# Gate-matrix matmuls of the gate stage in split float32r: high and low gate weights, new one-hot buffers and semaphores on four engines

A Trainium2 kernel in raw Bass, reviewed for correctness before it was run.

## The reference

~~~python
import jax, jax.numpy as jnp
from jax import lax
import numpy as np
D_MODEL = 1024
BATCH = 1
SEQ = 512
DEPTH = 1
DEC_BATCH = 8
DEC_SEQ = 1
PAST_LEN = 4096
PAGE_SIZE = 128
MIX = D_MODEL
RET_WIDTH = MIX // 2
RET_HEADS = 4
RET_DK = RET_WIDTH // RET_HEADS
RET_DV = RET_WIDTH // RET_HEADS
RET_CHUNK = 128
CONV_WIDTH = MIX - RET_WIDTH
CONV_K = 3
IN_COLS = 4 * RET_WIDTH + 3 * CONV_WIDTH
ROPE_BASE = 10000.0
PEER_HEADS = 8
PEER_NKEYS = 128
PEER_NEXPERTS = PEER_NKEYS * PEER_NKEYS
PEER_DKEY = 256
PEER_HALF = PEER_DKEY // 2
PEER_TOPK = 16
PEER_BLOCK = 128
N_MOD = 6
EPS = 1e-6
kernel_name = "hybrid_retention_shortconv_peer_step"
def rms_norm(x, g):
    xf = x.astype(jnp.float32)
    y = xf * lax.rsqrt(jnp.mean(xf * xf, axis=-1, keepdims=True) + EPS)
    return (y * g.astype(jnp.float32)).astype(x.dtype)
def modulate(x, shift, scale):
    return x * (1 + scale[:, None, :]) + shift[:, None, :]
def rotary(x, pos):
    half = x.shape[-1] // 2
    freqs = ROPE_BASE ** (-jnp.arange(half, dtype=jnp.float32) / half)
    ang = pos.astype(jnp.float32)[:, None] * freqs[None, :]
    cos = jnp.cos(ang)[None, :, None, :]
    sin = jnp.sin(ang)[None, :, None, :]
    x1, x2 = x[..., :half], x[..., half:]
    return jnp.concatenate([x1 * cos - x2 * sin, x1 * sin + x2 * cos], axis=-1)
def retention_log_decay():
    return jnp.log(1.0 - 2.0 ** (-5.0 - jnp.arange(RET_HEADS, dtype=jnp.float32)))
def retention_chunk(q, k, v, S0):
    L = q.shape[1]
    lg = retention_log_decay()
    idx = jnp.arange(L, dtype=jnp.float32)
    rel = idx[:, None] - idx[None, :]
    decay = jnp.where(rel[None] >= 0, jnp.exp(lg[:, None, None] * jnp.maximum(rel, 0.0)[None]), 0.0)
    scores = jnp.einsum('blhd,bmhd->bhlm', q, k) * decay[None]
    inner = jnp.einsum('bhlm,bmhe->blhe', scores, v)
    cross_decay = jnp.exp(lg[None, :] * (idx[:, None] + 1.0))
    cross = jnp.einsum('blhd,bhde->blhe', q, S0) * cross_decay[None, :, :, None]
    k_decay = jnp.exp(lg[None, :] * (L - 1.0 - idx[:, None]))
    S_new = jnp.exp(lg * L)[None, :, None, None] * S0 + jnp.einsum(
        'blhd,blhe->bhde', k * k_decay[None, :, :, None], v)
    return inner + cross, S_new
def retention_scan(q, k, v, S0):
    B, S, H, _ = q.shape
    C = RET_CHUNK if S % RET_CHUNK == 0 else S
    n = S // C
    def to_chunks(a):
        return a.reshape(B, n, C, H, a.shape[-1]).transpose(1, 0, 2, 3, 4)
    def step(Sc, blk):
        qc, kc, vc = blk
        o, Sn = retention_chunk(qc, kc, vc, Sc)
        return Sn, o
    S_fin, o = lax.scan(step, S0, (to_chunks(q), to_chunks(k), to_chunks(v)))
    o = o.transpose(1, 0, 2, 3, 4).reshape(B, S, H, v.shape[-1])
    return o, S_fin
def retention_group(q, k, v, g, S0, pos):
    B, S, _ = q.shape
    qf = rotary(q.astype(jnp.float32).reshape(B, S, RET_HEADS, RET_DK), pos)
    kf = rotary(k.astype(jnp.float32).reshape(B, S, RET_HEADS, RET_DK), pos) * (RET_DK ** -0.5)
    vf = v.astype(jnp.float32).reshape(B, S, RET_HEADS, RET_DV)
    o, S_new = retention_scan(qf, kf, vf, S0.astype(jnp.float32))
    mu = jnp.mean(o, axis=-1, keepdims=True)
    var = jnp.mean(jnp.square(o - mu), axis=-1, keepdims=True)
    o = ((o - mu) * lax.rsqrt(var + EPS)).reshape(B, S, RET_WIDTH)
    out = (jax.nn.silu(g.astype(jnp.float32)) * o).astype(q.dtype)
    return out, S_new
def short_conv_group(bg, cg, xv, conv_w, conv_b, buf):
    S = xv.shape[1]
    u = cg * xv
    ext = jnp.concatenate([buf.astype(u.dtype), u], axis=1)
    y = conv_b[None, None, :]
    for j in range(CONV_K):
        y = y + ext[:, j:j + S, :] * conv_w[j][None, None, :]
    return bg * y, ext[:, -(CONV_K - 1):, :]
def peer_ffn(h, w_q, sub_keys, u_tab, v_tab):
    B, S, D = h.shape
    t = h.reshape(B * S, D)
    T = t.shape[0]
    n_blocks = -(-T // PEER_BLOCK)
    pad = n_blocks * PEER_BLOCK - T
    t = jnp.pad(t, ((0, pad), (0, 0))).reshape(n_blocks, PEER_BLOCK, D)
    keys_f = sub_keys.astype(jnp.float32)
    def block(xb):
        P = xb.shape[0]
        q = jnp.einsum('pd,dk->pk', xb, w_q).astype(jnp.float32).reshape(P, PEER_HEADS, 2, PEER_HALF)
        s = jnp.einsum('phcd,hcnd->phcn', q, keys_f)
        s1, i1 = lax.top_k(s[:, :, 0], PEER_TOPK)
        s2, i2 = lax.top_k(s[:, :, 1], PEER_TOPK)
        cand = (s1[..., :, None] + s2[..., None, :]).reshape(P, PEER_HEADS, PEER_TOPK * PEER_TOPK)
        cidx = (i1[..., :, None] * PEER_NKEYS + i2[..., None, :]).reshape(P, PEER_HEADS, PEER_TOPK * PEER_TOPK)
        top_s, top_pos = lax.top_k(cand, PEER_TOPK)
        eidx = jnp.take_along_axis(cidx, top_pos, axis=-1).reshape(P, PEER_HEADS * PEER_TOPK)
        gate = jax.nn.softmax(top_s, axis=-1).reshape(P, PEER_HEADS * PEER_TOPK)
        u = u_tab[eidx]
        a = jax.nn.gelu(jnp.einsum('pd,ped->pe', xb, u))
        coef = gate.astype(xb.dtype) * a
        return jnp.einsum('pe,ped->pd', coef, v_tab[eidx])
    out = lax.map(block, t)
    return out.reshape(n_blocks * PEER_BLOCK, D)[:T].reshape(B, S, D)
def layer(x, c, pos, S0, buf, w_ada, b_ada, g_pre1, g_post1, g_pre2, g_post2,
          w_in, w_out, conv_w, conv_b, w_q, sub_keys, u_tab, v_tab):
    mod = jnp.einsum('bd,de->be', jax.nn.silu(c), w_ada) + b_ada[None, :]
    sh1, sc1, gt1, sh2, sc2, gt2 = jnp.split(mod, N_MOD, axis=-1)
    h = modulate(rms_norm(x, g_pre1), sh1, sc1)
    proj = jnp.einsum('bsd,dc->bsc', h, w_in)
    cuts = [RET_WIDTH, 2 * RET_WIDTH, 3 * RET_WIDTH, 4 * RET_WIDTH,
            4 * RET_WIDTH + CONV_WIDTH, 4 * RET_WIDTH + 2 * CONV_WIDTH]
    q, k, v, g, bg, cg, xv = jnp.split(proj, cuts, axis=-1)
    r_out, S_new = retention_group(q, k, v, g, S0, pos)
    c_out, buf_new = short_conv_group(bg, cg, xv, conv_w, conv_b, buf)
    m = jnp.einsum('bsc,cd->bsd', jnp.concatenate([r_out, c_out], axis=-1), w_out)
    x = x + gt1[:, None, :] * rms_norm(m, g_post1)
    h = modulate(rms_norm(x, g_pre2), sh2, sc2)
    f = peer_ffn(h, w_q, sub_keys, u_tab, v_tab)
    x = x + gt2[:, None, :] * rms_norm(f, g_post2)
    return x, S_new, buf_new
def setup_inputs(seed: int = 0) -> dict:
    key = jax.random.key(seed)
    ks = jax.random.split(key, 24)
    f32 = jnp.float32
    nrm = lambda k, shape, s: jax.random.normal(k, shape, f32) * s
    D = D_MODEL
    return {
        "x_prompt": nrm(ks[0], (BATCH, SEQ, D), 1.0),
        "x_sample": nrm(ks[1], (DEC_BATCH, DEC_SEQ, D), 1.0),
        "c_prompt": nrm(ks[2], (BATCH, D), 1.0),
        "c_sample": nrm(ks[3], (DEC_BATCH, D), 1.0),
        "state_ret": nrm(ks[4], (DEPTH, DEC_BATCH, RET_HEADS, RET_DK, RET_DV), 0.5),
        "cache_conv": nrm(ks[5], (DEPTH, DEC_BATCH, CONV_K - 1, CONV_WIDTH), 1.0),
        "w_ada": nrm(ks[6], (DEPTH, D, N_MOD * D), 0.5 * D ** -0.5),
        "b_ada": nrm(ks[7], (DEPTH, N_MOD * D), 0.01),
        "g_pre1": 1.0 + nrm(ks[8], (DEPTH, D), 0.05),
        "g_post1": 1.0 + nrm(ks[9], (DEPTH, D), 0.05),
        "g_pre2": 1.0 + nrm(ks[10], (DEPTH, D), 0.05),
        "g_post2": 1.0 + nrm(ks[11], (DEPTH, D), 0.05),
        "w_in": nrm(ks[12], (DEPTH, D, IN_COLS), D ** -0.5),
        "w_out": nrm(ks[13], (DEPTH, MIX, D), MIX ** -0.5),
        "conv_w": nrm(ks[14], (DEPTH, CONV_K, CONV_WIDTH), CONV_K ** -0.5),
        "conv_b": nrm(ks[15], (DEPTH, CONV_WIDTH), 0.01),
        "w_q": nrm(ks[16], (DEPTH, D, PEER_HEADS * PEER_DKEY), D ** -0.5),
        "sub_keys": nrm(ks[17], (DEPTH, PEER_HEADS, 2, PEER_NKEYS, PEER_HALF), PEER_HALF ** -0.5),
        "u_tab": nrm(ks[18], (DEPTH, PEER_NEXPERTS, D), D ** -0.5),
        "v_tab": nrm(ks[19], (DEPTH, PEER_NEXPERTS, D), PEER_HEADS ** -0.5),
    }
def reference(x_prompt, x_sample, c_prompt, c_sample, state_ret, cache_conv,
              w_ada, b_ada, g_pre1, g_post1, g_pre2, g_post2,
              w_in, w_out, conv_w, conv_b, w_q, sub_keys, u_tab, v_tab):
    pos_p = jnp.arange(SEQ, dtype=jnp.int32)
    pos_s = PAST_LEN + jnp.arange(DEC_SEQ, dtype=jnp.int32)
    xp, xs = x_prompt, x_sample
    rp_list, cp_list, rs_list, cs_list = [], [], [], []
    for l in range(DEPTH):
        params = (w_ada[l], b_ada[l], g_pre1[l], g_post1[l], g_pre2[l], g_post2[l],
                  w_in[l], w_out[l], conv_w[l], conv_b[l], w_q[l], sub_keys[l], u_tab[l], v_tab[l])
        S0_p = jnp.zeros((BATCH, RET_HEADS, RET_DK, RET_DV), jnp.float32)
        buf_p = jnp.zeros((BATCH, CONV_K - 1, CONV_WIDTH), xp.dtype)
        xp, Sp, bp = layer(xp, c_prompt, pos_p, S0_p, buf_p, *params)
        xs, Ss, bs = layer(xs, c_sample, pos_s, state_ret[l], cache_conv[l], *params)
        rp_list.append(Sp)
        cp_list.append(bp)
        rs_list.append(Ss)
        cs_list.append(bs)
    ret_state_prompt = jnp.stack(rp_list, axis=0)
    conv_cache_prompt = jnp.stack(cp_list, axis=0)
    ret_state_sample = jnp.stack(rs_list, axis=0)
    conv_cache_sample = jnp.stack(cs_list, axis=0)
    return (xp, xs, ret_state_prompt, conv_cache_prompt, ret_state_sample, conv_cache_sample)
_drawn_inputs = setup_inputs
def setup_inputs(seed=0):
    import zlib
    import numpy as np
    out = dict(_drawn_inputs(seed))
    spreads = {}
    factors = {'g_post2': 3.875, 'conv_b': 3.468}
    for name, (base, spread) in spreads.items():
        noise = np.random.default_rng([zlib.crc32(name.encode()), seed]).standard_normal(out[name].shape)
        drawn = base * np.exp(spread * noise) if base else spread * noise
        out[name] = __import__('jax').numpy.asarray(drawn.astype(out[name].dtype))
    for name, factor in factors.items():
        out[name] = (out[name] * factor).astype(out[name].dtype)
    return out
~~~

## The kernel before

This version passed the check below.

Parts that the change does not touch are left out, as marked.

~~~python
from contextlib import ExitStack
import numpy as np
import concourse.bass as bass
from concourse import mybir
F32 = mybir.dt.float32
F32R = mybir.dt.float32r
U32 = mybir.dt.uint32
ALU = mybir.AluOpType
ACT = mybir.ActivationFunctionType
AX = mybir.AxisListType
P = 128
D = 1024
KD = D // P
SEQ = 512
NS = 8
T = SEQ + NS
TH = T // 2
RH = 4
CHUNKS = SEQ // P
CK = 3
PAST = 4096
EPS = 1e-6
WC = 256
WB = WC // P
NSLOT = 3
PH = 8
NK = 128
TOPK = 16
HK = PH * TOPK
TT = 104
TILES = T // TT
CH = 26
TCH = TT // CH
NCH = T // CH
OH = 4
GB = 4
NGRP = NK // GB
AB = 12
AHEAD = AB * (TILES + 1)
AGRP = AHEAD // GB
NU = 2
LOWEST = -3.0e38
ADA, WIN, WOUT, WQ = "ada", "in", "out", "q"
ADA_AT = [part * KD // WB for part in (0, 2, 5, 6)]
# ... lines 45 to 53 left out
def build(nc, xT, cT, w_ada, b_ada, gains, w_in, w_out, w_q, keysT, utab, vtab, s0, conv_s, conv_w,
# ... lines 55 to 57 left out
    with outer:
        def sb(stack, name, shape, dt=F32, side="left"):
            return stack.enter_context(nc.sbuf_tensor(name, shape, dt, side=side))
        def sem(name):
            return outer.enter_context(nc.semaphore(name))
# ... lines 63 to 71 left out
        ps = outer.enter_context(nc.psum_tensor("ps", [P, 8, 512], F32))
# ... lines 73 to 118 left out
def u_product(nc, out, uh, ul, hh, hl, k):
# ... lines 120 to 123 left out
    return last
def positive(value):
    return not isinstance(value, int) or value > 0
def mixer_stage(nc, sem, sb, pair, halves, residual, on_chip, hh, hl, qp, io, w_dram):
# ... lines 128 to 130 left out
    with stack:
# ... lines 132 to 210 left out
        RING = 3
        SUMS = 3
# ... lines 213 to 229 left out
        V_AT, OUT_AT, Q_AT = 4, 14, 14 + D // WC
        MIXED = 1 + KD
        SECOND = MIXED + RH
        ROWS_1, ROWS_2, ROWS_3 = ADA_AT[1:]
        ADA_BANKS = (((0, 1), 2, 0), ((7,), 7, WC), ((0,), 2, 0))
        def ada_part(n):
            return 0 if n < ROWS_1 else 1 if n < ROWS_2 else 2
        with nc.Block() as block:
# ... lines 238 to 269 left out
            def _(pe):
# ... lines 271 to 310 left out
                def norm_sums(k, ready, count):
# ... lines 312 to 315 left out
                    if k == KD - 1:
                        last.then_inc(ss_mm, 1)
                def blocks(n_loads, each_k=None, turns=range(KD), behind=None):
                    for n in range(n_loads):
                        s = parts()
# ... lines 321 to 369 left out
                for hd in range(RH):
                    q, k = qk[:, 0, hd, :], qk[:, 1, hd, :]
                    for c in range(CHUNKS):
                        if hd:
                            pe.wait_ge(pr_ok, CHUNKS * (hd - 1) + c + 1)
                        nc.tensor.matmul(ps[:, c, 0:SEQ - c * P], k[:, c * P:(c + 1) * P], q[:, c * P:SEQ],
                                         start=True, stop=True).then_inc(sc_mm, 1)
                    if hd:
                        pe.wait_ge(kd_ok, CHUNKS * hd)
# ... lines 379 to 453 left out
            def _(act):
# ... lines 455 to 463 left out
                def high(i):
                    n = split[i]
                    act.wait_ge(w_slot[n % NSLOT], 16 * (n // NSLOT + 1))
                    if i >= 2:
                        act.wait_ge(*used[i - 2])
                    nc.scalar.activation(wh[:, i % 2], wr[:, n % NSLOT], ACT.Copy).then_inc(wh_ok, 1)
                def root(n):
                    act.wait_ge(ms_ok, n)
                    nc.scalar.activation(rs[:], rs[:], ACT.Sqrt).then_inc(rt_ok, 1)
                def high_h(n, shift):
                    base = (n - 1) * (1 + KD)
                    act.wait_ge(hk_ok, base + 1)
                    nc.scalar.activation(hh[:, :, SEQ:T], tsm[:], ACT.Copy).then_inc(hh_ok, 1)
                    for k in range(KD):
                        act.wait_ge(hk_ok, base + k + 2)
# ... lines 479 to 490 left out
                for i in range(OUT_AT):
                    if i + 1 < OUT_AT:
                        high(i + 1)
                    if i == V_AT + 1:
                        act.wait_ge(v_mm, 2)
                        nc.scalar.activation(vt[:], ps[:, 0:CHUNKS, :], ACT.Copy).then_inc(v_ok, 1)
                        nc.scalar.activation(vs[:], ps[:, CHUNKS, :], ACT.Copy).then_inc(v_ok, 1)
                    if V_AT + 2 <= i < V_AT + 4:
                        if i == V_AT + 2:
# ... lines 500 to 509 left out
                act.wait_ge(conv_ok, RH)
                nc.scalar.activation(hh[:, RH:KD], mix[:, RH:KD], ACT.Copy).then_inc(hc_ok, 1)
                act.wait_ge(in_misc, 16 * 5)
                for hd in range(RH):
# ... lines 514 to 516 left out
                    for c in range(CHUNKS):
                        nc.scalar.activation(kd[:, c, :], ps[:, 4, c * P:(c + 1) * P], ACT.Copy,
                                             scale=kde[:, hd, c:c + 1]).then_inc(kd_ok, 1)
                    copy_rows(1)
                    act.wait_ge(o_mm, hd + 1)
                    nc.scalar.activation(qk[:, 1, hd, 0:SEQ], ps[:, 5, :], ACT.Copy).then_inc(o_ok, 1)
                    act.wait_ge(st_mm, hd + 1)
                    nc.scalar.activation(so[:, hd, :], ps[:, 6, 0:P], ACT.Copy).then_inc(st_ok, 1)
                    copy_rows(1)
                copy_rows(1)
                act.wait_ge(o_mm, RH + 1)
                nc.scalar.activation(qk[:, 1, :, SEQ:T], ps[:, 2, 0:RH * NS].rearrange("p (h b) -> p h b", h=RH),
                                     ACT.Copy).then_inc(o_ok, 1)
                def high_rows(hd):
                    act.wait_ge(ret_ok, hd + 1)
                    nc.scalar.activation(hh[:, hd], mix[:, hd], ACT.Copy).then_inc(hh_ok, 1)
                for hd in range(RH):
                    if hd:
# ... lines 535 to 564 left out
                for b in range(2 * PH):
                    if b % WB == 0 and Q_AT + b // WB + 1 < len(split):
                        high(Q_AT + b // WB + 1)
                    act.wait_ge(proj_mm, Q2 + b + 1)
                    nc.scalar.activation(halves(qp[:, b, :]), pair((Q2 + b) % RING), ACT.Copy).then_inc(qp_ok, 1)
                act.wait_ge(qp_ok, 2 * PH)
            @block.gpsimd
            def _(pool):
                nc.gpsimd.memset(ext[:, :, 0:CK - 1], 0.0).then_inc(zero_ok, 1)
                for n in range(2 * RH):
                    pool.wait_ge(rot_mul, n + 1)
# ... lines 576 to 578 left out
                for hd in range(RH):
                    nc.gpsimd.tensor_scalar(state[:, :, hd, :], state[:, :, hd, :], 1.0 - 2.0 ** (-5 - hd),
                                            None, ALU.mult).then_inc(s0_ok, 1)
                pool.wait_ge(u_ok, RH)
                pool.wait_ge(in_misc, 16 * 5)
# ... lines 584 to 597 left out
            def _(dve):
# ... lines 599 to 607 left out
                def low(i):
                    dve.wait_ge(wh_ok, i + 1)
                    nc.vector.tensor_tensor(wl[:, i % 2], wr[:, split[i] % NSLOT], wh[:, i % 2].bitcast(F32),
                                            ALU.subtract).then_inc(wl_ok, 1)
                def coefficients(slot, part, g):
                    m = mod[:, part * KD:(part + 1) * KD, :]
# ... lines 614 to 633 left out
                def modulated(n, slot, shift, first_high):
# ... lines 635 to 639 left out
                    for k in range(KD + 2):
# ... lines 641 to 643 left out
                        if k == 1:
                            dve.wait_ge(hh_ok, first_high + 1)
                            nc.vector.tensor_tensor(hl[:, :, SEQ:T], tsm[:], hh[:, :, SEQ:T].bitcast(F32),
                                                    ALU.subtract).then_inc(hl_ok, 1)
                        if k >= 2:
                            dve.wait_ge(hh_ok, first_high + k)
                            nc.vector.scalar_tensor_tensor(
                                hl[:, k - 2, 0:SEQ], h[:, k - 2, 0:SEQ], mod[:, shift * KD + k - 2, 0:1],
                                hh[:, k - 2, 0:SEQ].bitcast(F32), ALU.add, ALU.subtract).then_inc(hl_ok, 1)
                inverse_rms(1)
                low(0)
# ... lines 655 to 757 left out
def gate_stage(nc, sem, sb, pair, halves, on_chip, qp, u_side, io):
    x, h, mod, cst, gain, co, tsm, rs, ps = on_chip
    hh, hl, us, uh, ul, a, u_in, uh_ok, ul_ok, u_mm, a_ok = (
        u_side[n] for n in ("hh", "hl", "us", "uh", "ul", "a", "u_in", "uh_ok", "ul_ok", "u_mm", "a_ok"))
    ident, iota = cst[:, 1, :], cst[:, 2, :]
    starts, widths = cst[0:TT, 3, 0:TOPK], cst[0:TT, 3, TOPK:TOPK + 8]
    BT = TT // OH
    BC = 2 * CH // OH
    CREDIT = 2
    STEPS = 22
    BANK_T, BANK_G = 1, 6
    ROW = [TOPK // (r + 1) for r in range(TOPK)]
    AT = [sum(ROW[:r]) for r in range(TOPK)]
    NC = sum(ROW)
    HEAD, TAIL = 1, 4
    STEP = [HEAD * KD + b * (AB - HEAD - TAIL) * KD // BT for b in range(BT + 1)]
    BEHIND = [-1 if r < HEAD else BT if r >= AB - TAIL else
              min(b for b in range(BT) if STEP[b + 1] >= (r + 1) * KD) for r in range(AB)]
    stack = ExitStack()
    with stack:
        keys = sb(stack, "keys", [P, 2 * PH, NK])
        qt = sb(stack, "qt", [P, 2 * PH, TT])
        on_h = h[:].rearrange("p k t -> p (k t)")
        s = on_h[0:TT, 0:2 * PH * NK].rearrange("p (j n) -> p j n", n=NK)
        s2 = on_h[0:TT, 2 * PH * NK:4 * PH * NK].rearrange("p (j n) -> p j n", n=NK)
        cand = sb(stack, "cand", [TT, PH, NC])
        cand2 = sb(stack, "cand2", [TT, PH, NC])
        top = sb(stack, "top", [TT, 2 * PH, TOPK])
        topi = sb(stack, "topi", [TT, 2 * PH, TOPK], U32)
        topf = sb(stack, "topf", [TT, 2 * PH, TOPK])
        diff = sb(stack, "diff", [TT, PH, TOPK])
        best = sb(stack, "best", [TT, PH, TOPK])
        pos = sb(stack, "pos", [TT, PH, TOPK], U32)
        posf = sb(stack, "posf", [TT, HK])
        start = sb(stack, "start", [TT, HK])
        over = sb(stack, "over", [TT, HK])
        ex = sb(stack, "ex", [TT, PH, TOPK])
        den = sb(stack, "den", [TT, PH])
        pick = sb(stack, "pick", [TT, 3, HK])
        pt = sb(stack, "pt", [P, 3, TT])
        eq1 = sb(stack, "eq1", [P, 2, OH, P])
        ga = sb(stack, "ga", [P, 2, OH, P])
        eq2 = sb(stack, "eq2", [P, 2, OH, P])
        stage = sb(stack, "stage", [P, 2, NK, CH])
        in_keys = sem("in_keys")
        qt_ok = sem("qt_ok")
        s_mm = sem("s_mm")
        s_ok = sem("s_ok")
        steps = sem("gate_dve")
        best_ok = sem("best_ok")
        ex_ok = sem("ex_ok")
        pick_ok = sem("pick_ok")
        pt_mm = sem("pt_mm")
        pt_ok = sem("pt_ok")
        eq1_ok = sem("eq1_ok")
        df2_ok = sem("df2_ok")
        eq2_ok = sem("eq2_ok")
        ga_ok = sem("ga_ok")
        g_mm = sem("gate_mm")
        g_ok = sem("gate_ok")
        kept = [sem(f"kept{c}") for c in range(2)]
        a_kept = [sem(f"a_kept{c}") for c in range(2)]
        settled = sem("settled")
        p_settled = sem("p_settled")
        with nc.Block() as block:
            @block.sync
            def _(sp):
                for c in range(2):
                    sp.sem_inc(a_kept[c], 16)
                sp.dma_start(keys[:], io["keysT"]).then_inc(in_keys, 16)
                u_of = io["utab"][0:AB * (TILES + 2)].rearrange("(i r) p k e -> i r p k e", r=AB)
                out = io["ahead"].rearrange("(i r) p t -> i r p t", r=AB)
                for r in range(NU):
                    sp.dma_start(us[:, r], io["utab"][r]).then_inc(u_in[r], 16)
                with sp.Fori(0, TILES + 1) as i:
                    for r in range(AB):
                        sp.wait_ge(ul_ok, i * AB + (r + 1))
                        nxt = u_of[bass.ds(i, 1), r + NU] if r + NU < AB else u_of[bass.ds(i + 1, 1), r + NU - AB]
                        sp.dma_start(us[:, r % NU], nxt.rearrange("i p k e -> (i p) k e")).then_inc(u_in[r % NU], 16)
                        sp.wait_ge(a_ok, i * AB + (r + 1))
                        sp.dma_start(out[bass.ds(i, 1), r].rearrange("i p t -> (i p) t"), a[:, r % 2])\
                            .then_inc(a_kept[r % 2], 16)
                for c in range(2):
                    sp.wait_ge(a_kept[c], 16 * (AHEAD // 2) + 16)
            @block.tensor
            def _(pe):
                def scores(i):
                    for m in range(4):
                        pe.wait_ge(qt_ok, i * 4 + (m + 1))
                        if m >= 2:
                            pe.wait_ge(s_ok, i * 4 + (m - 1))
                        elif m == BANK_T and positive(i):
                            pe.wait_ge(pt_ok, i)
                        for j in range(4 * m, 4 * m + 4):
                            last = nc.tensor.matmul(ps[0:TT, m % 2, (j % 4) * NK:(j % 4 + 1) * NK], qt[:, j, :],
                                                    keys[:, j, :], start=True, stop=True)
                        last.then_inc(s_mm, 1)
                def ahead(i, first, past):
                    for q in range(first, past):
                        r, k = q // KD, q % KD
                        if k == 0:
                            pe.wait_ge(ul_ok, i * AB + (r + 1))
                            if positive(i) or r >= 2:
                                pe.wait_ge(a_ok, i * AB + (r - 1))
                        last = u_product(nc, pair(u_pairs(r)), uh[:, r % 2], ul[:, r % 2], hh, hl, k)
                        if k == KD - 1:
                            last.then_inc(u_mm, 1)
                def matrix_and_ahead(i):
                    ahead(i, 0, STEP[0])
                    for b in range(BT):
                        if positive(i):
                            pe.wait_ge(eq2_ok, i * BT + (b + 1 - BT))
                            pe.wait_ge(ga_ok, i * BT + (b + 1 - BT))
                            pe.wait_ge(g_ok, i * BT + (b + 1 - BT))
                            for t in range(OH):
                                last = nc.tensor.matmul(ps[:, BANK_G + b % 2, t * P:(t + 1) * P],
                                                        ga[:, b % 2, t, :], eq2[:, b % 2, t, :],
                                                        start=True, stop=True)
                            last.then_inc(g_mm, 1)
                        ahead(i, STEP[b], STEP[b + 1])
                    ahead(i, STEP[BT], AB * KD)
                def turn(i):
                    pe.wait_ge(pick_ok, i + 1)
                    for j in range(3):
                        last = nc.tensor.transpose(ps[:, BANK_T, j * TT:(j + 1) * TT], pick[:, j, :],
                                                   ident[0:TT, 0:TT])
                    last.then_inc(pt_mm, 1)
                pe.sem_inc(g_mm, CREDIT)
                pe.wait_ge(in_keys, 16)
                scores(0)
                matrix_and_ahead(0)
                turn(0)
                with pe.Fori(1, TILES) as i:
                    scores(i)
                    matrix_and_ahead(i)
                    turn(i)
                matrix_and_ahead(TILES)
            @block.scalar
            def _(act):
                tiles_of_qp = qp[:].rearrange("p j (i t) -> p i j t", t=TT)
                chunks = io["gates"].rearrange("g p (i c) a t -> i c p g (a t)", c=TT // CH)
                def inputs(i):
                    for m in range(4):
                        if isinstance(i, int):
                            src = tiles_of_qp[:, i]
                        else:
                            act.wait_ge(s_mm, i * 4 + (m - 3))
                            src = tiles_of_qp[:, bass.ds(i, 1)].rearrange("p i j t -> p (i j) t")
                        nc.scalar.activation(qt[:, 4 * m:4 * m + 4, :], src[:, 4 * m:4 * m + 4, :], ACT.Copy)\
                            .then_inc(qt_ok, 1)
                    for m in range(4):
                        act.wait_ge(s_mm, i * 4 + (m + 1))
                        nc.scalar.activation(s[:, 4 * m:4 * m + 4, :], ps[0:TT, m % 2, :]
                                             .rearrange("p (j n) -> p j n", n=NK), ACT.Copy).then_inc(s_ok, 1)
                def high(m, r):
                    act.wait_ge(u_in[r % NU], m * (16 // NU) + (16 - 16 * (r % NU) // NU))
                    nc.scalar.activation(uh[:, r % 2], us[:, r % NU], ACT.Copy).then_inc(uh_ok, 1)
                def ahead(i, r):
                    act.wait_ge(u_mm, i * AB + (r + 1))
# ... lines 917 to 919 left out
                def store(i, c):
                    act.wait_ge(g_ok, i * BT + (-(-(c + 1) * CH // OH) - BT + CREDIT))
                    to = chunks[bass.ds(i - 1, 1), c] if not isinstance(i, int) else chunks[i - 1:i, c]
                    act.dma_start(to.rearrange("i p g a -> (i p) g a"),
                                  stage[:, c % 2].rearrange("p (g a) t -> p g (a t)", a=GB)).then_inc(kept[c % 2], 16)
                def copied(i, b):
                    act.wait_ge(g_mm, i * BT + (b + 1 - BT + CREDIT))
                    at, gates = b * OH, ps[:, BANK_G + b % 2, :].rearrange("p (t n) -> p t n", t=OH)
                    while at < (b + 1) * OH:
                        c = at // CH
                        upto = min((b + 1) * OH, (c + 1) * CH)
                        if at == c * CH:
                            act.wait_ge(kept[c % 2], i * 32 + (16 * (c // 2) - 16))
                        last = nc.scalar.activation(
                            stage[:, c % 2, :, at - c * CH:upto - c * CH].rearrange("p n t -> p t n"),
                            gates[:, at - b * OH:upto - b * OH, :], ACT.Copy)
                        at = upto
                    last.then_inc(g_ok, 1)
                def gated_and_ahead(i):
                    for b in range(BT):
                        if positive(i):
                            act.wait_ge(eq1_ok, i * BT + (b + 1 - BT))
                            for t in range(OH):
                                last = nc.scalar.activation(ga[:, b % 2, t, :], eq1[:, b % 2, t, :], ACT.Copy,
                                                            scale=pt[:, 2, b * OH + t:b * OH + t + 1])
                            last.then_inc(ga_ok, 1)
                            if b:
                                copied(i, b - 1)
                            for c in range(TT // CH):
                                if b - 2 == -(-(c + 1) * CH // OH) - 1:
                                    store(i, c)
                        for r in range(AB):
                            if BEHIND[r] + 1 == b:
                                ahead(i, r)
                    if positive(i):
                        copied(i, BT - 1)
                        store(i, TT // CH - 1)
                    for r in range(AB):
                        if BEHIND[r] + 1 == BT:
                            ahead(i, r)
                def softmax(i):
                    act.wait_ge(best_ok, i + 1)
                    nc.scalar.activation(ex[:], ex[:], ACT.Exp).then_inc(ex_ok, 1)
                    for r in range(AB - TAIL, AB):
                        ahead(i, r)
                    act.wait_ge(pt_mm, i + 1)
                    nc.scalar.activation(pt[:], ps[:, BANK_T, 0:3 * TT].rearrange("p (j t) -> p j t", j=3), ACT.Copy)\
                        .then_inc(pt_ok, 1)
                act.sem_inc(g_ok, CREDIT)
                for c in range(2):
                    act.sem_inc(kept[c], 16)
                for r in range(2):
                    high(r, r)
                inputs(0)
                gated_and_ahead(0)
                softmax(0)
                with act.Fori(1, TILES) as i:
                    inputs(i)
                    gated_and_ahead(i)
                    softmax(i)
                gated_and_ahead(TILES)
                for r in range(AB - TAIL, AB):
                    ahead(TILES, r)
                for c in range(2):
                    act.wait_ge(kept[c], 32 * TILES + 16)
            @block.gpsimd
            def _(pool):
                with pool.Fori(1, TILES + 1) as i:
                    pool.wait_ge(pt_ok, i)
                    for b in range(BT):
                        pool.wait_ge(g_mm, i * BT + (b + 1 - BT))
                        nc.gpsimd.tensor_tensor(eq2[:, b % 2], iota.unsqueeze(1).to_broadcast([P, OH, P]),
                                                pt[:, 1, b * OH:(b + 1) * OH].unsqueeze(2).to_broadcast([P, OH, P]),
                                                ALU.subtract).then_inc(df2_ok, 1)
                        pool.wait_ge(df2_ok, i * BT + (b + 1 - BT))
                        pool.sem_inc(p_settled, 1)
                        nc.gpsimd.tensor_scalar(eq2[:, b % 2], eq2[:, b % 2], 0.0, None, ALU.is_equal).then_inc(eq2_ok, 1)
            @block.vector
            def _(dve):
                def low(m, r):
                    dve.wait_ge(uh_ok, m + 1)
                    nc.vector.tensor_tensor(ul[:, r % 2], us[:, r % NU], uh[:, r % 2].bitcast(F32), ALU.subtract)\
                        .then_inc(ul_ok, 1)
                def one_hot(i, b):
                    if b == 0:
                        dve.wait_ge(pt_ok, i)
                    dve.wait_ge(g_mm, i * BT + (b + 1 - BT))
                    nc.vector.tensor_tensor(eq1[:, b % 2], iota.unsqueeze(1).to_broadcast([P, OH, P]),
                                            pt[:, 0, b * OH:(b + 1) * OH].unsqueeze(2).to_broadcast([P, OH, P]),
                                            ALU.is_equal).then_inc(eq1_ok, 1)
                def batch(i, b):
                    if b < BT and positive(i):
                        one_hot(i, b)
                    for r in range(AB):
                        if BEHIND[r] + 2 == b:
                            low(i * AB + (r + 2), r)
                def choose(i):
                    done = [0]
                    calls = [0]
                    batches = [0]
                    def step(ins):
                        done[0] += 1
                        ins.then_inc(steps, 1)
                    def settle():
                        dve.wait_ge(steps, i * STEPS + done[0])
                        dve.sem_inc(settled, 1)
                    def between():
                        calls[0] += 1
                        if calls[0] % 4 == 0 and batches[0] < BT:
                            batch(i, batches[0])
                            batches[0] += 1
                    sets = range(2 * PH)
                    for j in sets:
                        if j % 4 == 0:
                            dve.wait_ge(s_ok, i * 4 + (j // 4 + 1))
                            dve.sem_inc(settled, 1)
                        last = nc.vector.max(top[:, j, 0:8], s[:, j, :])
                        if j == 2 * PH - 1:
                            step(last)
                        between()
                    settle()
                    for j in sets:
                        last = nc.vector.match_replace(s2[:, j, :], top[:, j, 0:8], s[:, j, :], LOWEST)
                        if j == 2 * PH - 1:
                            step(last)
                        between()
                    for j in sets:
                        nc.vector.max_index(topi[:, j, 0:8], top[:, j, 0:8], s[:, j, :])
                        between()
                    settle()
                    for j in sets:
                        last = nc.vector.max(top[:, j, 8:16], s2[:, j, :])
                        if j == 2 * PH - 1:
# ... lines 1053 to 1057 left out
                    while r < TOPK:
                        n = ROW.count(ROW[r])
                        w = ROW[r]
                        last = nc.vector.tensor_tensor(
                            cand[:, :, AT[r]:AT[r] + n * w].rearrange("p h (a b) -> p h a b", b=w),
                            both[:, 0, :, r:r + n].unsqueeze(3).to_broadcast([TT, PH, n, w]),
                            both[:, 1, :, 0:w].unsqueeze(2).to_broadcast([TT, PH, n, w]), ALU.add)
                        r += n
                    step(last)
# ... lines 1067 to 1091 left out
                    nc.vector.tensor_tensor(diff[:, :, 1:TOPK], keys_at[:, 0, :, 1:TOPK],
                                            keys_at[:, 0, :, 0:TOPK - 1], ALU.subtract)
                    settle()
                    for j in range(PH):
                        last = nc.vector.max_index(pos[:, j, 8:16], best[:, j, 8:16], cand2[:, j, :])
                        between()
                    step(last)
                    nc.vector.tensor_tensor(ex[:], best[:], best[:, :, 0:1].to_broadcast([TT, PH, TOPK]),
                                            ALU.subtract).then_inc(best_ok, 1)
                    settle()
                    step(nc.vector.tensor_copy(posf[:], pos[:].rearrange("p h k -> p (h k)")))
                    while batches[0] < BT + 2:
                        batch(i, batches[0])
                        batches[0] += 1
                    settle()
                    work = s2[:].rearrange("p j n -> p (j n)").rearrange("p (k a) -> p k a", a=TOPK)
# ... lines 1108 to 1110 left out
                    nc.vector.tensor_scalar(over[:], posf[:], -float(AT[8]), 0.0, ALU.add, ALU.max)
                    step(nc.vector.tensor_tensor(work, posf[:].unsqueeze(2).to_broadcast([TT, HK, TOPK]),
                                                 starts.unsqueeze(1).to_broadcast([TT, HK, TOPK]), ALU.is_ge))
                    settle()
                    wide = work2[:, :, 0:8]
                    step(nc.vector.tensor_tensor(wide, work[:, :, 1:9],
                                                 widths.unsqueeze(1).to_broadcast([TT, HK, 8]), ALU.mult))
                    dve.wait_ge(steps, i * STEPS + done[0])
                    step(nc.vector.tensor_tensor(by_head(work), by_head(work),
                                                 diff[:].unsqueeze(2).to_broadcast(shape), ALU.mult))
                    step(nc.vector.tensor_reduce(start[:], wide, AX.X, ALU.add))
                    dve.wait_ge(steps, i * STEPS + (done[0] - 1))
# ... lines 1123 to 1125 left out
                    settle()
                    step(nc.vector.tensor_tensor(posf[:], posf[:], start[:], ALU.subtract))
                    settle()
                    low(i * AB + (AB - TAIL + 2), AB - TAIL)
                    step(nc.vector.tensor_tensor(work, posf[:].unsqueeze(2).to_broadcast([TT, HK, TOPK]),
                                                 iota[0:TT, 0:TOPK].unsqueeze(1).to_broadcast([TT, HK, TOPK]),
                                                 ALU.is_equal))
                    dve.wait_ge(ex_ok, i + 1)
                    step(nc.vector.tensor_reduce(den[:], ex[:], AX.X, ALU.add))
                    settle()
                    step(nc.vector.tensor_tensor(by_head(work), by_head(work),
                                                 keys_at[:, 1].unsqueeze(2).to_broadcast(shape), ALU.mult))
                    step(nc.vector.reciprocal(den[:], den[:]))
                    settle()
                    nc.vector.tensor_tensor(pick[:, 2, :].rearrange("p (h k) -> p h k", h=PH), ex[:],
                                            den[:].unsqueeze(2).to_broadcast([TT, PH, TOPK]), ALU.mult)
                    nc.vector.tensor_reduce(pick[:, 1, :], work, AX.X, ALU.add).then_inc(pick_ok, 1)
                    for r in range(AB - TAIL + 1, AB):
                        low(i * AB + (r + 2), r)
                    assert done[0] == STEPS, done[0]
                for r in range(2):
                    low(r, r)
                choose(0)
                with dve.Fori(1, TILES) as i:
                    choose(i)
                for b in range(BT + 2):
                    batch(TILES, b)
                for r in range(AB - TAIL, AB):
                    low(TILES * AB + (r + 2), r)
                dve.wait_ge(ul_ok, AHEAD + 2)
def expert_stage(nc, sem, sb, pair, halves, residual, on_chip, u_side, io):
    x, h, mod, cst, gain, co, tsm, rs, ps = on_chip
    hh, hl, us, uh, ul, a, u_in, uh_ok, ul_ok, u_mm, a_ok = (
        u_side[n] for n in ("hh", "hl", "us", "uh", "ul", "a", "u_in", "uh_ok", "ul_ok", "u_mm", "a_ok"))
    ones = cst[:, 0, :]
    DH = D // 2
    KH = KD // 2
    stack = ExitStack()
    with stack:
        vs = sb(stack, "vblk", [P, 2, GB, DH])
        vh = sb(stack, "vh", [P, GB, D], F32R)
        vl = sb(stack, "vl", [P, GB, D], F32R)
        gt = sb(stack, "gt", [P, 2, NCH, GB, CH])
        aa = sb(stack, "aa", [P, GB, T])
        ch = sb(stack, "ch", [P, 2, GB, T], F32R)
        cl = sb(stack, "cl", [P, 2, GB, T], F32R)
        acc = h
        squares = gt[:].rearrange("p a c g t -> p (a c g t)").rearrange("p (k t) -> p k t", k=KD)
        v_in = [sem(f"v_in{n}") for n in range(2)]
# ... lines 1175 to 1187 left out
        def groups(eng, step):
            step(0, 0)
            with eng.Fori(0, AGRP // 2 - 1) as i:
                step(i * 2 + 1, 1, ahead=True)
                step(i * 2 + 2, 0, ahead=True)
            step(AGRP - 1, 1)
            with eng.Fori(AGRP // 2, NGRP // 2 - 1) as i:
# ... lines 1195 to 1199 left out
        def kind(g, ahead):
            if ahead is not None:
                return "ahead" if ahead else "make"
            return "ahead" if g < AGRP else "make" if g < NGRP else None
        with nc.Block() as block:
            @block.sync
            def _(sp):
# ... lines 1207 to 1214 left out
                def load_a(i, j, wait):
                    if wait is not None:
                        sp.wait_ge(cl_ok, wait)
                    sp.dma_start(aa[:, j % GB], a_pairs_of[bass.ds(i, 1), j].rearrange("i p t -> (i p) t"))\
                        .then_inc(aa_in[j % GB], 16)
                def load_v(i, s, f, wait):
                    if wait is not None:
                        sp.wait_ge(vl_ok, wait)
                    sp.dma_start(vs[:, f], v_pairs_of[bass.ds(i, 1), s, f].rearrange("i p j d -> (i p) j d"))\
                        .then_inc(v_in[f], 16)
                def load_g(i, s, wait):
                    if wait is not None:
                        sp.wait_ge(c_ok, wait)
                    sp.dma_start(gt[:, s], g_pairs_of[bass.ds(i, 1), s].rearrange("i p c a t -> (i p) c a t"))\
# ... lines 1229 to 1272 left out
            def _(pe):
                def step(g, parity, ahead=None):
                    if kind(g, ahead) == "make":
                        for j in range(GB):
# ... lines 1277 to 1307 left out
            def _(act):
                def high_v(g, f):
                    act.wait_ge(v_in[f], g * 16 + 16)
                    act.wait_ge(f_mm, g * KD + (f + 1) * KH)
                    nc.scalar.activation(vh[:, :, f * DH:(f + 1) * DH], vs[:, f], ACT.Copy).then_inc(vh_ok, 1)
                def step(g, parity, ahead=None):
                    what = kind(g, ahead)
                    for j in range(GB) if what else ():
                        n = g * GB + j
                        src = aa[:, j] if what == "ahead" else a[:, j % 2]
                        if what == "make":
# ... lines 1319 to 1323 left out
                            if not (isinstance(g, int) and g == NGRP - 1 and j + 2 >= GB):
                                act.wait_ge(u_in[j % NU], n * (16 // NU) + (16 + 16 - 16 * (j % NU) // NU))
                                nc.scalar.activation(uh[:, j % 2], us[:, j % NU], ACT.Copy).then_inc(uh_ok, 1)
                        act.wait_ge(c_ok, n + 1)
                        if positive(g):
                            act.wait_ge(f_mm, g * KD)
                        nc.scalar.activation(ch[:, parity, j], src, ACT.Copy).then_inc(ch_ok, 1)
                    if what and positive(g):
                        for f in range(2):
# ... lines 1333 to 1343 left out
            def _(dve):
# ... lines 1345 to 1357 left out
                def by_chunk(ap):
                    return ap.rearrange("p (c t) -> p c t", t=CH)
                def step(g, parity, ahead=None):
                    what = kind(g, ahead)
                    for j in range(GB) if what else ():
# ... lines 1363 to 1396 left out
def kernel(**inputs):
# ... lines 1398 to 1440 left out
    laid["consts"] = np.ascontiguousarray(np.stack(
        [np.ones((P, P)), np.eye(P), np.tile(np.arange(P), (P, 1)), rows]).transpose(1, 0, 2).astype(f32))
    laid["starts"] = np.repeat(np.eye(P, dtype=f32)[:, P - NS:, None], P, 2)
    nc = bacc.Bacc("TRN2", target_bir_lowering=False, num_devices=1)
    args = {k: nc.dram_tensor(k, v.shape, F32, kind="ExternalInput").ap() for k, v in laid.items()}
    outs = {"yT": (P, KD, T), "ret_p": (P, RH, P), "conv_p": (P, RH, CK - 1), "ret_s": (P, NS, RH, P),
            "conv_so": (P, RH, CK - 1, NS)}
    args |= {k: nc.dram_tensor(k, v, F32, kind="ExternalOutput").ap() for k, v in outs.items()}
    args["gates_dram"] = nc.dram_tensor("gates_dram", (NGRP, P, NCH, GB, CH), F32, kind="Internal").ap()
    args["ahead_dram"] = nc.dram_tensor("ahead_dram", (AHEAD, P, T), F32, kind="Internal").ap()
# ... lines 1451 to 1459 left out
~~~

## The change

The change moves the matmuls that build the expert gate matrix from plain fp32 operands to float32r operands. The gate weight is split into a float32r high part `gh` and a residual `gl`; each multiplies the first one-hot (`ga` on the scalar engine, `gb` on the vector engine), and both products accumulate in PSUM against a float32r second one-hot. The vector engine's extra product is spread between the top-k instructions so that it stays two calls behind the one-hot it reads. The aim is a cheaper gate matmul at close to fp32 accuracy.

~~~diff
--- before.py
+++ after.py
@@ -794,11 +794,15 @@
         ex = sb(stack, "ex", [TT, PH, TOPK])
         den = sb(stack, "den", [TT, PH])
         pick = sb(stack, "pick", [TT, 3, HK])
         pt = sb(stack, "pt", [P, 3, TT])
+        gh = sb(stack, "gh", [P, TT], F32R)
+        gl = sb(stack, "gl", [P, TT])
         eq1 = sb(stack, "eq1", [P, 2, OH, P])
-        ga = sb(stack, "ga", [P, 2, OH, P])
-        eq2 = sb(stack, "eq2", [P, 2, OH, P])
+        ga = sb(stack, "ga", [P, 2, OH, P], F32R)
+        gb = sb(stack, "gb", [P, 2, OH, P], F32R)
+        df2 = sb(stack, "df2", [P, 2, OH, P])
+        eq2 = sb(stack, "eq2", [P, 2, OH, P], F32R)
         stage = sb(stack, "stage", [P, 2, NK, CH])
         in_keys = sem("in_keys")
         qt_ok = sem("qt_ok")
         s_mm = sem("s_mm")
@@ -811,9 +815,11 @@
         pt_ok = sem("pt_ok")
         eq1_ok = sem("eq1_ok")
         df2_ok = sem("df2_ok")
         eq2_ok = sem("eq2_ok")
+        gl_ok = sem("gl_ok")
         ga_ok = sem("ga_ok")
+        gb_ok = sem("gb_ok")
         g_mm = sem("gate_mm")
         g_ok = sem("gate_ok")
         kept = [sem(f"kept{c}") for c in range(2)]
         a_kept = [sem(f"a_kept{c}") for c in range(2)]
@@ -867,13 +873,15 @@
                     for b in range(BT):
                         if positive(i):
                             pe.wait_ge(eq2_ok, i * BT + (b + 1 - BT))
                             pe.wait_ge(ga_ok, i * BT + (b + 1 - BT))
+                            pe.wait_ge(gb_ok, i * BT + (b + 1 - BT))
                             pe.wait_ge(g_ok, i * BT + (b + 1 - BT))
                             for t in range(OH):
-                                last = nc.tensor.matmul(ps[:, BANK_G + b % 2, t * P:(t + 1) * P],
-                                                        ga[:, b % 2, t, :], eq2[:, b % 2, t, :],
-                                                        start=True, stop=True)
+                                for n, gated in enumerate((gb, ga)):
+                                    last = nc.tensor.matmul(ps[:, BANK_G + b % 2, t * P:(t + 1) * P],
+                                                            gated[:, b % 2, t, :], eq2[:, b % 2, t, :],
+                                                            start=(n == 0), stop=(n == 1))
                             last.then_inc(g_mm, 1)
                         ahead(i, STEP[b], STEP[b + 1])
                     ahead(i, STEP[BT], AB * KD)
                 def turn(i):
@@ -940,9 +948,9 @@
                         if positive(i):
                             act.wait_ge(eq1_ok, i * BT + (b + 1 - BT))
                             for t in range(OH):
                                 last = nc.scalar.activation(ga[:, b % 2, t, :], eq1[:, b % 2, t, :], ACT.Copy,
-                                                            scale=pt[:, 2, b * OH + t:b * OH + t + 1])
+                                                            scale=gh[:, b * OH + t:b * OH + t + 1].bitcast(F32))
                             last.then_inc(ga_ok, 1)
                             if b:
                                 copied(i, b - 1)
                             for c in range(TT // CH):
@@ -962,8 +970,9 @@
                     nc.scalar.activation(ex[:], ex[:], ACT.Exp).then_inc(ex_ok, 1)
                     for r in range(AB - TAIL, AB):
                         ahead(i, r)
                     act.wait_ge(pt_mm, i + 1)
+                    nc.scalar.activation(gh[:], ps[:, BANK_T, 2 * TT:3 * TT], ACT.Copy)
                     nc.scalar.activation(pt[:], ps[:, BANK_T, 0:3 * TT].rearrange("p (j t) -> p j t", j=3), ACT.Copy)\
                         .then_inc(pt_ok, 1)
                 act.sem_inc(g_ok, CREDIT)
                 for c in range(2):
@@ -987,14 +996,14 @@
                 with pool.Fori(1, TILES + 1) as i:
                     pool.wait_ge(pt_ok, i)
                     for b in range(BT):
                         pool.wait_ge(g_mm, i * BT + (b + 1 - BT))
-                        nc.gpsimd.tensor_tensor(eq2[:, b % 2], iota.unsqueeze(1).to_broadcast([P, OH, P]),
+                        nc.gpsimd.tensor_tensor(df2[:, b % 2], iota.unsqueeze(1).to_broadcast([P, OH, P]),
                                                 pt[:, 1, b * OH:(b + 1) * OH].unsqueeze(2).to_broadcast([P, OH, P]),
                                                 ALU.subtract).then_inc(df2_ok, 1)
                         pool.wait_ge(df2_ok, i * BT + (b + 1 - BT))
                         pool.sem_inc(p_settled, 1)
-                        nc.gpsimd.tensor_scalar(eq2[:, b % 2], eq2[:, b % 2], 0.0, None, ALU.is_equal).then_inc(eq2_ok, 1)
+                        nc.gpsimd.tensor_scalar(eq2[:, b % 2], df2[:, b % 2], 0.0, None, ALU.is_equal).then_inc(eq2_ok, 1)
             @block.vector
             def _(dve):
                 def low(m, r):
                     dve.wait_ge(uh_ok, m + 1)
@@ -1002,12 +1011,21 @@
                         .then_inc(ul_ok, 1)
                 def one_hot(i, b):
                     if b == 0:
                         dve.wait_ge(pt_ok, i)
+                        nc.vector.tensor_tensor(gl[:], pt[:, 2, :], gh[:].bitcast(F32), ALU.subtract)\
+                            .then_inc(gl_ok, 1)
                     dve.wait_ge(g_mm, i * BT + (b + 1 - BT))
                     nc.vector.tensor_tensor(eq1[:, b % 2], iota.unsqueeze(1).to_broadcast([P, OH, P]),
                                             pt[:, 0, b * OH:(b + 1) * OH].unsqueeze(2).to_broadcast([P, OH, P]),
                                             ALU.is_equal).then_inc(eq1_ok, 1)
+                def gated_low(i, b):
+                    if b == 0:
+                        dve.wait_ge(gl_ok, i)
+                    dve.wait_ge(eq1_ok, i * BT + (b + 1 - BT))
+                    nc.vector.tensor_tensor(gb[:, b % 2], eq1[:, b % 2],
+                                            gl[:, b * OH:(b + 1) * OH].unsqueeze(2).to_broadcast([P, OH, P]),
+                                            ALU.mult).then_inc(gb_ok, 1)
                 def batch(i, b):
                     if b < BT and positive(i):
                         one_hot(i, b)
                     for r in range(AB):
@@ -1027,8 +1045,10 @@
                         calls[0] += 1
                         if calls[0] % 4 == 0 and batches[0] < BT:
                             batch(i, batches[0])
                             batches[0] += 1
+                        if calls[0] % 4 == 2 and 0 < batches[0] <= BT and positive(i) and calls[0] // 4 <= BT:
+                            gated_low(i, batches[0] - 1)
                     sets = range(2 * PH)
                     for j in sets:
                         if j % 4 == 0:
                             dve.wait_ge(s_ok, i * 4 + (j // 4 + 1))
@@ -1149,8 +1169,10 @@
                 with dve.Fori(1, TILES) as i:
                     choose(i)
                 for b in range(BT + 2):
                     batch(TILES, b)
+                    if b < BT:
+                        gated_low(TILES, b)
                 for r in range(AB - TAIL, AB):
                     low(TILES * AB + (r + 2), r)
                 dve.wait_ge(ul_ok, AHEAD + 2)
 def expert_stage(nc, sem, sb, pair, halves, residual, on_chip, u_side, io):
~~~

## The check

The check is the build for the chip, then a run in the instruction-level simulator with its race detector on. The run must end, and the outputs must be finite and agree with the reference within bounds. The ways it can end:

A. it passes
B. a data race: two accesses to the same memory (SBUF, PSUM or DRAM) that nothing orders, a PSUM bank conflict among them
C. a semaphore race: a wait that different increments can meet, or an increment or clear that is not ordered with a wait and can change what the wait sees
D. deadlock or hang: instructions wait on each other for ever, whether the build finds the cycle, the simulator stops, or the run times out
E. NaN or inf turns up in an output or on the way
F. wrong values: finite, but they differ from the reference by more than the check allows
G. a read of memory that was never written or still holds another tile's data, or an access out of bounds
H. the build refuses the kernel: no space, an operand or instruction that the hardware rules do not allow, or a check of the builder such as low-precision accumulation
I. the chip stops the program with an error

## The review, before the run

**Trip counts of the new vector work.** Here BT = 104/4 = 26. `batch` number m-1 is issued at call 4m, and `gated_low(i, m-1)` at call 4m+2, for m = 1..26. The last `gated_low` therefore needs call 106.
- The visible loops, plus the ones the omitted lines must hold, give five loops over 16 sets and five over 8 heads, so 120 calls. Losing one 8-head loop would still leave 112.
- `calls[0] // 4 <= BT` stops a repeat at m = 27.
- Tile 0 is excluded by `positive(i)`, and the last tile has its own `gated_low(TILES, b)`.
- `gb_ok` therefore rises 26 times for each of tiles 1..5, which matches `pe.wait_ge(gb_ok, i * BT + (b + 1 - BT))`.
- `gl_ok` rises once per tile 1..5, which matches `dve.wait_ge(gl_ok, i)`.

**Deadlock.** `one_hot(b)` waits for `g_mm`, which with CREDIT = 2 means the matmuls of batch b-2 are done. Those need `gb(b-2)`, issued at call 4b-2, before call 4b+4.
- `gated_low(b)` now follows the `low` calls of batch b. They need scalar step b-1, which needs `copied(b-2)` and a `u_mm` sent after matrix b-2. Neither depends on `gb(b-1)` or `gb(b)`.
- The `s_ok` waits falling between are met by `inputs(i)`, which precedes all gate work on the scalar engine. No cycle.

**`gh`.** It is written on the scalar engine just before `pt`, whose `pt_ok` covers both because the engine is in order. The kernel already relies on this with `last.then_inc(ga_ok, 1)`.
- Vector reads come after `pt_ok`, scalar reads after `eq1_ok`.
- The rewrite waits for `pt_mm`, which follows `turn(i)`. That follows `pick_ok` and every `ga_ok`/`gb_ok` wait of the tile, so all readers are finished.

**`gl`.** The read after the write is held by `gl_ok`. The next write comes after `pt_ok` of the next tile, which implies every `gb` was consumed.

**`eq1`, `gb`, `ga`, `eq2`, `df2`.** Each has two slots, and 26 is even, so parity carries across tiles. Rewriting a slot waits for `g_mm` of batch b-2, and those matmuls waited for `ga_ok`, `gb_ok` and `eq2_ok`. The new vector read of `eq1` is thereby closed, and so is the Pool read of `df2`. The `df2` write is still awaited through `df2_ok`.

**PSUM.** For each `t`, `gb` starts and `ga` accumulates at once, before the next `t` starts. The Trainium skill's PSUM page says a start clears written bits over the whole bank but leaves the data, so finished neighbouring columns survive. The extra read of `BANK_T` by `gh` precedes `pt_ok`, for which `scores` waits before reusing the bank.

**Numerics and types.** Residual against `gh[:].bitcast(F32)` is the idiom already used for `uh`/`ul`. `eq1 * gh` is already representable, `gb` rounds only the residual, and the one-hots are exact. `df2` stays F32, so every writer of the float32r operands has a float32r output. All operands start at partition 0.

**Space.** The addition is 416 + 416 + 4096 + 4096 = 9024 bytes per partition.
- Gate-stage buffers come to about 66.4 kB before the change, `qp` to 33.3 kB, and the long-lived tensors to about 102 kB. The new total is about 211 kB.
- The Trainium skill's SBUF page gives about 208 KiB, 212992 bytes, as usable.
- The expert stage, which already built, needs about 107.4 kB beside the same long-lived tensors, so the new gate stage exceeds it by only some 1.3 kB.
- It fits unless the omitted allocations are larger than their uses suggest.

**Least trusted.** First the tight SBUF total. Second is `nc.gpsimd.tensor_scalar(eq2[:, b % 2], df2[:, b % 2], ...)` with a float32r output, since no visible earlier code has Pool write that type. The values are only 0 and 1, so a refusal by the build is the only real danger.

Chances: A 0.85, B 0.02, C 0.01, D 0.02, E 0.005, F 0.015, G 0.005, H 0.07, I 0.005.

Forecast: A

## The result

The version passed the check.

## Which parts matter

Each of these was run through the same check:

- the change without its part at lines 991 to 996 (from `nc.gpsimd.tensor_tensor(eq2[:, b % 2], iota.unsqueeze(1).to_broadcast(`) of the kernel before: passed the check

## Why

The explanation below comes from the code and two passing runs. One run is the full change. The other is the change without its part at lines 991 to 996.

**Count of vector products.** In `between()`, batch m-1 is issued at call 4m and its low product at call 4m+2. `BT` is 104/4 = 26, so the last product is due at call 106.
- The guard `calls[0] // 4 <= BT` accepts 106 (106 // 4 = 26) and refuses 110 (27), so batch 25 is not multiplied twice.
- With fewer than 106 calls, the later `while batches[0] < BT + 2` would still issue the batches but not every `gated_low`. The tensor engine's `pe.wait_ge(gb_ok, i * BT + (b + 1 - BT))` would then never be met (not run).
- Part of `choose` is left out. The full run ended, which shows the calls suffice, but not their exact number.

**`gh` and `gl`.** The scalar engine writes `gh` before `pt`, and `pt`'s activation carries `pt_ok`.
- The vector engine subtracts only after `dve.wait_ge(pt_ok, i)`. The scale operand of `ga` is read only after `eq1_ok`, which itself follows `pt_ok`.
- `gl_ok` rises once for each of tiles 1 to 5, and the reader of `gl` waits with `dve.wait_ge(gl_ok, i)`. That wait also orders the read after the write on the same engine.
- Writing `gh` after the instruction that increments `pt_ok` would leave the vector read of `gh` unordered (not run).

**Two slots.** `eq1`, `ga`, `gb` and `eq2` use `b % 2`, and 26 is even, so the parity continues across tiles. A slot is rewritten after a `g_mm` wait two batches back, and that matmul waited for all its operands. Without the new `gb_ok` wait, the matmul's read of `gb` would lose its order (not run).

**PSUM order.** The loop over `(gb, ga)` is inside the loop over `t`, so each column block is opened and closed before the next start. With the loops exchanged, each later start would clear the written bits of the whole bank. On the chip the `ga` products of the first three blocks would then overwrite their `gb` products instead of adding to them (not run). The lost part is only the residual.

**The `df2` buffer.** The run without lines 991 to 996 decides this place. There the Pool engine writes the difference straight into the float32r `eq2` and compares it in place, and the check still passes. The separate F32 buffer is therefore not needed for the check. The likely reason, though some lines that prepare the key indices are left out, is that `iota` and `pt[:, 1]` hold whole numbers below 128, so a nonzero difference stays nonzero. The `df2_ok` wait orders the two Pool instructions in both forms.

**Space.** Of the 9024 added bytes per partition, `df2` takes 4096. The build accepted the total, but the remaining margin is not shown.

**Not settled.** No run omits `gl` and `gb`, so whether the high part alone would stay within the bounds is unknown. Any gain in speed is also not shown.

## On a chip

The order from the write of `gh` to its later use as a scale rests on the semaphore carried by the next scalar instruction, which assumes that `gh` has landed by then; no chip run is shown. The Trainium skill's VectorE page reports stale same-engine reads on trn2 when nothing separates two instructions, but here the activation of `pt` and a round trip through `eq1_ok` lie between. How float32r rounding in the simulator compares with the chip is supported by nothing shown.

## The review in hindsight

The forecast was right. The deciding steps were the count that puts the last `gated_low` at call 106, the chain from `pt_ok` through `gb_ok` and `g_mm`, and the observation that `gb` and `ga` close each column block before the next start. Each was closed with a line or a number.

The float32r output on the Pool engine was the second least trusted place. The full run settled it, and the run without lines 991 to 996 goes further, since there both Pool instructions write float32r and the second also reads it. The remark "`df2` stays F32, so every writer of the float32r operands has a float32r output" holds for the change as written. The run without lines 991 to 996 adds that the check passes without using the extra buffer.

The figure of 120 calls and the space total depended partly on lines left out. The review gave both as estimates with a margin, which was fair.

## What to carry to other kernels

When an instruction stream is spread by a call counter over other work, compute the call at which the last item is due and check that the counter reaches it and that no item repeats. When one matmul becomes an accumulating pair and several blocks share a PSUM bank, check that each block's pair is finished before the next start. When an operand is split into high and low parts, give each new buffer its own ordered writer, reader and reuse. An added scratch buffer may not be what keeps the result right; a run without it tells whether that check needs it.
